# A change to a kernel

A Trainium2 kernel in Tile. Each change is traced through the code before it is run; then its result is given, and at the end why.

## The inputs

From the reference program:

~~~python
D_MODEL = 2048
BATCH = 1
SEQ = 512
DEPTH = 2
CHUNK = 64
EPS = 1e-6
NEG = -1e30
CONV_K = 4
HD_A = 128
W_A = D_MODEL // 2
H_A = W_A // HD_A
LOOKBACK = 8
BAND = (LOOKBACK + 1) * CHUNK
REL_MAX = 256
H_B = 4
W_B = D_MODEL // 2
HD_B = W_B // H_B
FORGET_BIAS = 3.0
W_C = D_MODEL // 2
N_BLK_C = 8
BLK_C = W_C // N_BLK_C
C_RG = 8.0
HD_D = 128
W_D = D_MODEL // 2
H_D = W_D // HD_D
EV_SIZES = (W_A, W_A, W_A, W_A, W_B, W_B, W_B, W_B, W_B, 2 * H_B)
OD_SIZES = (W_C, W_C, W_D, W_D, W_D, W_D, H_D, H_D)
EV_IN = sum(EV_SIZES)
OD_IN = sum(OD_SIZES)
W_EV = W_A + W_B
W_OD = W_C + W_D
N_EVEN = (DEPTH + 1) // 2
N_ODD = DEPTH // 2
kernel_name = "hybrid_chunkattn_mlstm_rglru_gdn"
_drawn_inputs = setup_inputs
def setup_inputs(seed: int = 0) -> dict:
    key = jax.random.key(seed)
    ks = jax.random.split(key, 24)
    f32 = jnp.float32
    ne, no = N_EVEN, N_ODD
    def nrm(k, shape, scale):
        return scale * jax.random.normal(k, shape, f32)
    x = nrm(ks[0], (BATCH, SEQ, D_MODEL), 1.0)
    ev_norm = 1.0 + nrm(ks[1], (ne, D_MODEL), 0.05)
    ev_w_in = nrm(ks[2], (ne, D_MODEL, EV_IN), D_MODEL ** -0.5)
    ev_if_bias = jnp.concatenate([nrm(ks[3], (ne, H_B), 0.1), FORGET_BIAS + nrm(ks[4], (ne, H_B), 0.5)], axis=-1)
    ev_qn_gain = 1.0 + nrm(ks[5], (ne, HD_A), 0.05)
    ev_kn_gain = 1.0 + nrm(ks[6], (ne, HD_A), 0.05)
    ev_rel_bias = nrm(ks[7], (ne, H_A, 2 * REL_MAX + 1), 0.2)
    ev_w_out = nrm(ks[8], (ne, W_EV, D_MODEL), W_EV ** -0.5)
    od_norm = 1.0 + nrm(ks[9], (no, D_MODEL), 0.05)
    od_w_in = nrm(ks[10], (no, D_MODEL, OD_IN), D_MODEL ** -0.5)
    od_conv_c_w = nrm(ks[11], (no, CONV_K, W_C), CONV_K ** -0.5)
    od_conv_c_b = nrm(ks[12], (no, W_C), 0.01)
    od_gate_w = nrm(ks[13], (no, N_BLK_C, BLK_C, 2 * BLK_C), BLK_C ** -0.5)
    od_gate_b = nrm(ks[14], (no, 2 * W_C), 0.1)
    a0 = jax.random.uniform(ks[15], (no, W_C), f32, minval=0.9, maxval=0.999)
    sig = a0 ** (1.0 / C_RG)
    od_lambda = jnp.log(sig) - jnp.log1p(-sig)
    od_conv_d_w = nrm(ks[16], (no, CONV_K, 3 * W_D), CONV_K ** -0.5)
    od_a_log = jnp.log(jax.random.uniform(ks[17], (no, H_D), f32, minval=1.0, maxval=16.0))
    u = jax.random.uniform(ks[18], (no, H_D), f32)
    dt = jnp.exp(np.log(0.001) + u * (np.log(0.1) - np.log(0.001)))
    od_dt_bias = dt + jnp.log(-jnp.expm1(-dt))
    od_onorm = 1.0 + nrm(ks[19], (no, HD_D), 0.05)
    od_w_out = nrm(ks[20], (no, W_OD, D_MODEL), W_OD ** -0.5)
    return {"x": x, "ev_norm": ev_norm, "ev_w_in": ev_w_in, "ev_if_bias": ev_if_bias, "ev_qn_gain": ev_qn_gain, "ev_kn_gain": ev_kn_gain, "ev_rel_bias": ev_rel_bias, "ev_w_out": ev_w_out, "od_norm": od_norm, "od_w_in": od_w_in, "od_conv_c_w": od_conv_c_w, "od_conv_c_b": od_conv_c_b, "od_gate_w": od_gate_w, "od_gate_b": od_gate_b, "od_lambda": od_lambda, "od_conv_d_w": od_conv_d_w, "od_a_log": od_a_log, "od_dt_bias": od_dt_bias, "od_onorm": od_onorm, "od_w_out": od_w_out}
def setup_inputs(seed=0):
    import zlib
    import numpy as np
    out = dict(_drawn_inputs(seed))
    spreads = {}
    factors = {'ev_qn_gain': 8.0,
     'ev_kn_gain': 8.0,
     'ev_rel_bias': 6.326,
     'od_conv_c_b': 3.801,
     'od_gate_b': 6.434,
     'od_onorm': 3.581}
    for name, (base, spread) in spreads.items():
        noise = np.random.default_rng([zlib.crc32(name.encode()), seed]).standard_normal(out[name].shape)
        drawn = base * np.exp(spread * noise) if base else spread * noise
        out[name] = jnp.asarray(drawn.astype(out[name].dtype))
    for name, factor in factors.items():
        out[name] = (out[name] * factor).astype(out[name].dtype)
    return out
~~~

## The kernel

This version passes the check below. Parts that the changes do not touch are left out, as marked.

~~~python
from collections import deque
from contextlib import ExitStack
import concourse.bass as bass
import concourse.tile as tile
from concourse import mybir
from concourse.masks import make_identity
F32 = mybir.dt.float32
F32R = mybir.dt.float32r
I32 = mybir.dt.int32
AF = mybir.ActivationFunctionType
ALU = mybir.AluOpType
AX = mybir.AxisListType
PSUM = bass.MemoryType.PSUM
P = 128
S = 512
# ... lines 16 to 26 left out
LEAD = 3
GROUP0 = 4
WARM = 11
EPS = 1e-6
NEG = -1e30
C_G0, C_G1, C_IFB, C_GQ, C_GK = 0, 16, 32, 33, 34
C_CW, C_CB, C_GBR, C_GBI, C_LAM = 35, 67, 75, 83, 91
C_DW, C_ALOG, C_DTB, C_ON = 99, 195, 196, 197
C_N = 198
Y0_ORDER = [t for i in range(4) for t in (8 + 2 * i, 9 + 2 * i, 2 * i, 2 * i + 1)]
Y1_ORDER = list(range(4)) + [8 + i for i in range(8)] + list(range(4, 8))
FIRST0 = [(0, n) for n in ("k0", "k1", "q0", "q1")] + [(1, "k0"), (1, "k1")]
STREAM0 = []
for _h in range(4):
    STREAM0 += [("p", [(_h, "k0"), (_h, "k1")])] * (_h > 1) + [("p", [(_h, "q0"), (_h, "q1")])] * (_h > 0)
    if _h % 2 == 0:
        STREAM0.append(("v", "v", _h // 2, (_h, _h + 1)))
    STREAM0 += [("p", [(2 * _h, "k"), (2 * _h, "q")]), ("p", [(_h, "o0"), (_h, "z0")]), ("p", [(_h, "o1"), (_h, "z1")])]
    if _h % 2 == 0:
        STREAM0.append(("v", "va", 2 + _h // 2, range(2 * _h, 2 * _h + 4)))
    STREAM0 += [("p", [(2 * _h + 1, "k"), (2 * _h + 1, "q")]), ("p", [(2 * _h, "z"), (2 * _h + 1, "z")])]
STREAM0.insert(-3, STREAM0.pop(-2))
# ... lines 49 to 55 stand in the diff
    "at.exp": 2, "at.sq": 2, "at.ss": 5, "at.sc": 5, "at.tr": 5, "at.pv": 3,
    "dk.silu": 5, "dk.tr": 7, "dk.kk": 5,
    "inv.z32": 4, "inv.t32": 2, "inv.z64": 4, "inv.t64": 2,
    "dh.kq": 5, "dh.vt": 1, "dh.first": 4, "dh.ks": 1, "dh.xr": 2, "dh.kv": 2, "dh.ss": 4,
    "lru.x": 2, "lru.g": 9,
}
class Net:
    def __init__(self, ctx, tc, a):
        self.tc, self.nc, self.a = tc, tc.nc, a
        nc = self.nc
        pool = lambda n, b, **k: ctx.enter_context(tc.tile_pool(name=n, bufs=b, **k))
        self.cp = pool("const", 1)
        self.actp = pool("act", 1)
        self.ep = pool("ev", 1)
        self.wp = pool("w", 1)
        self.pp = pool("pp", 4, space=PSUM)
        self.pm = pool("pm", 4, space=PSUM)
        self.dr = pool("dram", 1, space=bass.MemoryType.DRAM)
        self.n = 0
        self.cst = self.cp.tile([P, C_N], F32, name="cst")
        nc.sync.dma_start(self.cst, a["cst"])
        self.ident = self.cp.tile([P, P], F32, name="ident")
        make_identity(nc, self.ident)
        self.ones_r = self.cp.tile([P, P], F32R, name="ones_r")
        nc.scalar.activation(self.ones_r, self.ident, AF.Copy, bias=1.0, scale=0.0)
        self.ones = self.ones_r.bitcast(F32)
        self.zeros_r = self.cp.tile([P, P], F32R, name="zeros_r")
        nc.scalar.activation(self.zeros_r, self.ident, AF.Copy, scale=0.0)
        self.epsc = {}
        ps = self.psum("warm")
        for _ in range(WARM):
            nc.tensor.matmul(ps[:, :P], self.ident, self.ident, start=True, stop=True)
        self.x1d = self.dr.tile([KT, P, S], F32, name="x1d")
        self.units, self.ndma, self.nform, self.nsplit, self.nback = [], 0, 0, 0, 0
        self.jobs, self.active = deque(), []
# ... lines 91 to 97 stand in the diff
        return f"{s}{self.n}"
    def col(self, c, n=1):
        return self.cst[:, c : c + n]
    def bias_col(self, v):
        if v not in self.epsc:
            t = self.cp.tile([P, 1], F32, name=self.uid("bc"))
            self.nc.vector.memset(t, v)
            self.epsc[v] = t
        return self.epsc[v]
    def psum(self, label="pm"):
        return self.pm.tile([P, S], F32, tag="pm", name=self.uid(label.replace(".", "_") + "_"))
    def tmp(self, dtype=F32):
        return self.ep.tile([P, S], dtype, tag="tmp", name=self.uid("tmp"), bufs=TMPS)
    def ev(self, dtype=F32):
        return self.ep.tile([P, S + 4], dtype, tag="ev", name=self.uid("ev"), bufs=EVS)[:, :S]
    def ev2(self, dtype=F32):
        t = self.slot(dtype)
        return t[:, 0], t[:, 1]
    def small(self, n, w, tag="sm", bufs=8):
        return self.mp.tile([P, w], F32, tag=tag, name=self.uid(tag), bufs=bufs)[:n]
    def slot(self, dtype=F32):
        return self.actp.tile([P, 2, S], dtype, tag="act", name=self.uid("act"), bufs=SLOTS)
    def tiles(self, specs, group=1):
# ... lines 121 to 135 left out
        return self.wp.tile([P, KW, P], F32, tag="wr", name=self.uid("wr"), bufs=RAWS)
    def load(self, u):
# ... lines 138 to 142 left out
        if kind == "g":
            if k0 == 0:
                s["g"] = self.ev()
# ... lines 146 to 159 left out
    def form(self, s, f):
# ... lines 161 to 163 left out
        sub = lambda o, x, y: nc.vector.tensor_tensor(o, x, y, ALU.subtract)
# ... lines 165 to 173 left out
    def split_weights(self, u):
# ... lines 175 to 185 left out
        nc.scalar.activation(h, w, AF.Copy)
        nc.vector.tensor_tensor(l, w, h.bitcast(F32), ALU.subtract)
# ... lines 188 to 196 left out
    def run(self):
        nc = self.nc
        n = len(self.units)
        for u in range(n):
            while self.ndma < min(n, u + 5 + AHEAD):
                self.load(self.ndma)
                self.ndma += 1
            while self.nform < min(n, u + 1 + AHEAD + FORM):
                self.form(*self.units[self.nform])
                self.nform += 1
            while self.nsplit < min(n, u + 1 + AHEAD):
                self.split_weights(self.nsplit)
                self.nsplit += 1
            while self.nback < min(n, u + 1 + BACK):
# ... lines 211 to 219 left out
                s["ps"] = self.pp.tile([P, S], F32, tag="pp", name=self.uid("pp")) if s["i"] < 4 else self.psum()
# ... lines 221 to 232 left out
    def back(self, s, k0):
        for p in self.takes(s, k0):
            if p in self.spilt:
                self.t[p] = t = self.ev()
                self.nc.sync.dma_start(t, self.spilt.pop(p))
    def operands(self, s, k0, now):
        for act, k in self.takes(s, k0):
            while now and (act, k) not in self.x and (act, k) not in self.t:
# ... lines 241 to 243 left out
        if isinstance(k0, str):
            while now and len(self.xt.get(s["act"], ())) < SP:
                self.tick()
    def all_sums(self, act):
        self.xt[act] = []
        while (act, 0) not in self.full:
            yield
        yield from self.wait("sums." + act)
        for j in range(SP):
            while any((act, k) not in self.full for k in (2 * j, 2 * j + 1)):
# ... lines 254 to 256 left out
    def sums(self, act, j):
# ... lines 258 to 260 left out
        if gain is not None:
            t = self.tmp()
            nc.scalar.activation(t, b1, AF.Copy, scale=self.col(gain + 2 * j))
# ... lines 264 to 267 left out
        stt = lambda o, x, y: nc.vector.scalar_tensor_tensor(o, x, g, y, ALU.mult, ALU.subtract)
        nc.vector.tensor_tensor(f[:, 0], b1[:, H:], b1[:, :H], ALU.subtract)
# ... lines 270 to 274 left out
        nc.scalar.activation(h, f, AF.Copy)
        yield from self.wait("sums")
        nc.vector.tensor_tensor(l, f, h.bitcast(F32), ALU.subtract)
        return h, l
    def unit_pair(self, s, f):
# ... lines 280 to 285 left out
        if isinstance(f, str):
# ... lines 287 to 298 left out
            if f in "65":
                e = s["e" + f] = self.ep.tile([P, S], F32, tag="ee", name=self.uid("ee"), bufs=2)
                nc.scalar.activation(e, ps, AF.Copy)
# ... lines 302 to 310 left out
        ps = s["ab"[row]]
# ... lines 312 to 326 left out
            nc.tensor.matmul(s["ps"], self.zeros_r, self.x[s["act"], 0][:, 0], start=True, stop=False)
        ps = s["ps"]
# ... lines 329 to 338 left out
            s["ps"] = [self.pp.tile([P, S], F32, tag="pp", name=self.uid("pp")) for _ in range(4)]
        h, l = [w.rearrange("p k f -> p (k f)") for w in s.pop(k)]
        x = self.x[s["act"], k]
        for b, ps in enumerate(s["ps"]):
# ... lines 343 to 350 left out
    def tick(self):
        while len(self.active) < self.nact and self.jobs:
            self.active.append(self.jobs.popleft())
# ... lines 354 to 356 left out
    def drain(self):
        while self.active or self.jobs:
            self.tick()
    def scaled(self, t, ps, add, scale=1.0):
        nc = self.nc
        tt = nc.vector.tensor_tensor
        if add is None or not add[1]:
            c = S if add is None else H
            if scale == 1.0:
                tt(t[:, :c], ps[:, :c], self.rb[:, :c], ALU.mult)
            else:
                nc.vector.scalar_tensor_tensor(t[:, :c], ps[:, :c], scale, self.rb[:, :c], ALU.mult, ALU.mult)
        if add is not None:
            c = 0 if add[1] else H
            tt(t[:, c:], ps[:, c:], add[0][:, c:], ALU.add)
            if scale == 1.0:
                tt(t[:, c:], t[:, c:], self.rb[:, c:], ALU.mult)
            else:
                nc.vector.scalar_tensor_tensor(t[:, c:], t[:, c:], scale, self.rb[:, c:], ALU.mult, ALU.mult)
    def evict(self, key, scale=1.0):
        def done(ps, add=None):
            t = self.ev()
            self.scaled(t, ps, add, scale)
            self.t[key] = t
        return done
    def evict_pad(self, key):
        def done(ps):
            nc = self.nc
            t = self.ep.tile([P, S + 4], F32, tag="ev", name=self.uid("cv"), bufs=EVS)
# ... lines 386 to 389 left out
    def evict_tok(self, keys, rc):
        vd = self.dr.tile([4, P, S], F32, name=self.uid("vd"))
        def done(b, ps):
            t = self.ev()
            self.nc.scalar.activation(t, ps, AF.Copy, scale=self.rcol[:, rc + b : rc + b + 1])
            self.nc.gpsimd.dma_start(vd[b], t)
            if b == 3:
                for k in keys:
                    self.t[k] = vd
        return done
    def values(self, vd, f):
        nc = self.nc
        r = self.ev()
        nc.sync.dma_start(self.c4(r), vd[:, :, f : f + P].rearrange("b p c -> p b c"))
        yield from self.wait("vals")
        t = self.slot(F32R)
        nc.scalar.activation(t[:, 0], r, AF.Copy)
        yield
        nc.vector.tensor_tensor(t[:, 1], r, t[:, 0].bitcast(F32), ALU.subtract)
        return t
    def weighted(self, op, v, p):
        for j, (n, c, q) in enumerate(((0, 0, 0), (1, 0, P), (2, 0, 2 * P), (2, 2 * P, 2 * P))):
            vt = [v[:, i, j * P : j * P + P] for i in range(2)]
            self.product(op[:, q:], vt, [t[:, c : c + S - q] for t in p[n]], start=j == 0, stop=j == 3)
# ... lines 414 to 424 left out
    def wait(self, n):
        for _ in range(LAG[n] if isinstance(n, str) else n):
            yield
# ... lines 428 to 433 left out
    def take(self, *keys):
        while any(k not in self.t for k in keys):
            yield
        r = [self.t.pop(k) for k in keys]
        return r if len(r) > 1 else r[0]
    def split(self, act, k, src, gain=None):
# ... lines 440 to 446 left out
        if gain is None:
            nc.scalar.activation(h, src, AF.Copy)
            nc.vector.tensor_tensor(l, src, h.bitcast(F32), ALU.subtract)
        else:
            nc.scalar.activation(h, src, AF.Copy, scale=gain)
            nc.vector.scalar_tensor_tensor(l, src, gain, h.bitcast(F32), ALU.mult, ALU.subtract)
    def rsqrt(self, ps, scale, eps, newton=True, out=None):
        nc = self.nc
        y = self.tmp()
        nc.scalar.activation(y, ps, AF.Ln, bias=self.bias_col(eps), scale=scale)
        yield
        nc.scalar.activation(y, y, AF.Exp, scale=-0.5)
        if newton:
            x = self.tmp()
            nc.vector.tensor_scalar(x, ps, scale, eps, ALU.mult, ALU.add)
# ... lines 462 to 469 left out
    def parts(self, src, w=S):
        t = self.slot(F32R)
        h, l = t[:, 0, :w], t[:, 1, :w]
        self.nc.scalar.activation(h, src, AF.Copy)
        yield from self.wait("parts")
        self.nc.vector.tensor_tensor(l, src, h.bitcast(F32), ALU.subtract)
# ... lines 476 to 481 left out
    def part_sum(self, sq, label):
        nc = self.nc
        h, l = self.tmp(F32R), self.tmp(F32R)
        nc.scalar.activation(h, sq, AF.Copy)
        yield
        nc.vector.tensor_tensor(l, sq, h.bitcast(F32), ALU.subtract)
        yield from self.wait(label)
        ps = self.psum(label)
        nc.tensor.matmul(ps, self.ones_r, h, start=True, stop=False)
        nc.tensor.matmul(ps, self.ones_r, l, start=False, stop=True)
        return ps
    def rsqrt_cols(self, s):
        nc = self.nc
        w = s.shape[1]
        y, t = self.small(P, w), self.small(P, w)
        nc.vector.tensor_scalar(y.bitcast(I32), s.bitcast(I32), 1, None, ALU.arith_shift_right)
        nc.vector.tensor_scalar(y.bitcast(I32), y.bitcast(I32), -1, 0x5F3759DF, ALU.mult, ALU.add)
        for _ in range(3):
            nc.vector.tensor_tensor(t, y, y, ALU.mult)
            nc.vector.tensor_tensor(t, t, s, ALU.mult)
            nc.vector.tensor_scalar(t, t, -0.5, 1.5, ALU.mult, ALU.add)
            nc.vector.tensor_tensor(y, y, t, ALU.mult)
        return y
    def row_norm(self, acc):
        nc = self.nc
        ps = self.psum("row")
        nc.tensor.matmul(ps, self.ones, acc, start=True, stop=True)
        yield from self.rsqrt(ps, 1.0 / 2048, EPS, out=self.rb)
    def log1p_exp_neg_abs(self, z, n, w=S):
# ... lines 511 to 514 left out
        nc.scalar.activation(e, u, AF.Exp, scale=-1.0)
        yield from self.wait(2)
        nc.vector.tensor_scalar(u, e, 1.0, None, ALU.add)
        nc.vector.scalar_tensor_tensor(e, u, -1.0, e, ALU.add, ALU.subtract)
# ... lines 519 to 521 left out
        nc.vector.tensor_tensor(u, u, e, ALU.subtract)
        return u
    def gate_rows(self, ps):
        nc = self.nc
        g = self.ev()[:32]
# ... lines 527 to 532 left out
    def silu2(self, t):
        nc = self.nc
        th = self.tmp()
        nc.scalar.activation(th, t, AF.Tanh, scale=0.5)
# ... lines 537 to 539 left out
    def c4(self, t):
        return t.rearrange("p (c t) -> p c t", c=4)
    def col_bc(self, t):
        return t.unsqueeze(2).broadcast_to([P, 4, P])
    def mask_bc(self, t):
        return t.unsqueeze(1).broadcast_to([P, 4, P])
    def triangle(self, low, base=0):
        t = self.cp.tile([P, P], F32, name=self.uid("tri"))
        self.nc.gpsimd.memset(t, 0.0)
        self.nc.gpsimd.affine_select(t, t, [[1, P]], ALU.is_ge, low, base=base, channel_multiplier=-1)
        return t
    def layer0(self):
# ... lines 552 to 554 left out
        self.mp = self.phase.enter_context(self.tc.tile_pool(name="m0", bufs=1))
        self.rb = self.cp.tile([P, S], F32, name="rb")
        self.acc = self.cp.tile([P, S], F32, name="acc")
        self.tri = self.triangle(-NEG)
        gates = [(a["wg0"], "x0", self.keep("g0"))]
        ev = lambda h, n: self.evict((h, n), 1.0 / 16 if n[0] == "q" and len(n) > 1 else 1.0)
        first = [(a["wi0"][i], "x0", ev(*n)) for i, n in enumerate(FIRST0)]
# ... lines 562 to 575 left out
        for b in STREAM0:
            if b[0] == "v":
                keys = [(g, b[1]) for g in b[3]]
                self.tiles_tok(a["wv"][b[2]], "x0", self.evict_tok(keys, 4 if b[1] == "v" else 0))
            else:
                self.pairs([(a["ws0"][n], a["wd0"][n], "x0", [ev(*t) for t in b[1]])])
                n += 1
        self.jobs += [self.start0(raw), self.all_sums("x0")]
        for h in range(4):
            self.jobs += [self.mlstm_head(h), self.attn_head(2 * h), self.attn_head(2 * h + 1)]
        self.jobs += [self.all_sums("y0")]
        done = [self.residual0(m) for m in range(KT)]
        self.tiles([(a["wo0"][m], "y0", done[m]) for m in range(GROUP0)], GROUP0)
        self.pairs([(a["wso0"][i], a["wdo0"][i], "y0", done[m : m + 2]) for i, m in enumerate(range(GROUP0, KT, 2))])
    def start0(self, raw):
        nc = self.nc
        yield from self.wait("row0")
        for k in range(KT):
            q = self.tmp() if k else self.acc
            nc.gpsimd.tensor_tensor(q, raw[k], raw[k], ALU.mult)
            if k:
                nc.gpsimd.tensor_tensor(self.acc, self.acc, q, ALU.add)
            if k % 2:
                yield
        yield from self.row_norm(self.acc)
        yield from self.wait("rcol")
        ps = self.psum("rcol")
        for b in range(4):
            nc.tensor.transpose(ps[:, b : b + 1], self.rb[:1, b * P : b * P + P], self.ident[:1, :1])
        self.rcol = self.cp.tile([P, 8], F32, name="rcol")
        nc.vector.tensor_scalar(self.rcol[:, :4], ps[:, :4], 0.5, None, ALU.mult)
        nc.vector.tensor_scalar(self.rcol[:, 4:], ps[:, :4], 0.25, None, ALU.mult)
# ... lines 608 to 614 stand in the diff
        self.onh = self.cp.tile([P, 1], F32, name="onh")
        nc.vector.tensor_scalar(self.onh, self.col(C_ON), 0.5, None, ALU.mult)
    def residual0(self, m):
        def early():
            early.r = self.ev()
            self.nc.sync.dma_start(early.r, self.a["xT"][:, m, :])
        def done(ps, add=None):
            r = self.residual(early.r, ps, add)
            self.nc.sync.dma_start(self.x1d[m], r)
            if m < KT - 4:
                self.spilt["x1", m] = self.x1d[m]
            else:
                self.t["x1", m] = r
            self.active.append(self.squares(m, r))
        done.early = early
        return done
    def residual(self, r, ps, add):
        nc = self.nc
        if add is not None:
            c = 0 if add[1] else H
            nc.vector.tensor_tensor(r[:, c:], r[:, c:], add[0][:, c:], ALU.add)
        nc.vector.tensor_tensor(r, r, ps, ALU.add)
# ... lines 637 to 645 left out
    def mlstm_gates(self, g):
        nc = self.nc
        nc.vector.tensor_scalar(g, g, self.cst[:32, C_IFB : C_IFB + 1], None, ALU.add)
        lf = self.ev()
# ... lines 650 to 653 left out
        nc.vector.scalar_tensor_tensor(lf[:4], lf[:4], 0.0, l1p, ALU.min, ALU.subtract)
        one = self.tmp()
        nc.vector.memset(one[:4], 1.0)
        b = self.ev()[:4]
        nc.vector.tensor_tensor_scan(b, one[:4], lf[:4], 0.0, ALU.mult, ALU.add)
        c = self.ev()[:4]
        nc.vector.tensor_tensor(c, g[:4], b, ALU.subtract)
# ... lines 661 to 664 left out
        nc.scalar.activation(mt[:, 1], b, AF.Exp, scale=-1.0)
        self.rows0 = self.dr.tile([4, 2, S], F32, name="rows0")
# ... lines 667 to 671 left out
        self.ccol = self.mp.tile([P, 16], F32, name="ccol")
        nc.vector.tensor_copy(self.ccol, cp[:, :16])
        self.t["gates0"] = True
    def mlstm_head(self, h):
        nc, mp = self.nc, self.mp
        while "gates0" not in self.t:
            yield
        k2 = yield from self.take((h, "k0"), (h, "k1"))
# ... lines 680 to 682 left out
        q2 = yield from self.take((h, "q0"), (h, "q1"))
# ... lines 684 to 686 left out
        while self.turn < 3 * h:
# ... lines 688 to 692 left out
        nc.gpsimd.tensor_tensor(self.c4(md), self.c4(mb), self.mask_bc(self.tri), ALU.add)
        off = [0, 512, 896, 1280]
        pk = mp.tile([P, 1408], F32, tag="pk", name=self.uid("pk"), bufs=1)
        nc.gpsimd.memset(pk[:, 1152:1280], 0.0)
        yield from self.wait("ml.md")
        held = {}
        def decay(j):
            b = self.ccol[:, 4 * j + h : 4 * j + h + 1]
            nc.scalar.activation(pk[:, off[j] : off[j] + P], md[:, j * P : j * P + P], AF.Exp, bias=b, scale=-1.0)
            if j < 3:
                nc.scalar.activation(pk[:, off[j] + P : off[j] + S - j * P], mb[:, j * P + P :], AF.Exp, bias=b, scale=-1.0)
# ... lines 704 to 722 left out
        self.turn += 1
        tb = self.tmp()
        nc.sync.dma_start(tb, self.rows0[h, 1].partition_broadcast(P))
        vd = yield from self.take((h, "v"))
        yield from self.wait("ml.sum")
        den = yield from self.part_sum(sm, "ml.den")
        rd = self.ev()
# ... lines 730 to 733 left out
        for i in range(2):
# ... lines 735 to 738 left out
            hb = self.ev()
            nc.vector.tensor_tensor(hb, rd, ps, ALU.mult)
            o = yield from self.take((h, f"o{i}"))
            t = self.tmp()
            nc.scalar.activation(t, o, AF.Tanh, scale=0.5)
            nc.vector.scalar_tensor_tensor(hb, t, 1.0, hb, ALU.add, ALU.mult)
            z = yield from self.take((h, f"z{i}"))
# ... lines 746 to 749 left out
    def attn_head(self, h):
        nc, mp = self.nc, self.mp
        bt = self.ev()
        nc.sync.dma_start(bt, self.a["biasT"][h])
        nc.gpsimd.memset(bt[:64, 448:], NEG)
        gains = self.small(P, 2)
        nc.vector.tensor_scalar(gains[:, 0:1], self.col(C_GK), -1.0 / 256, None, ALU.mult)
        nc.vector.tensor_scalar(gains[:, 1:2], self.col(C_GQ), -(128.0 ** -0.5) / 256, None, ALU.mult)
        qk, ps = [], []
        for n in "kq":
            qk.append((yield from self.take((h, n))))
            sq = self.tmp()
            nc.scalar.activation(sq, qk[-1], AF.Square)
            ps.append((yield from self.part_sum(sq, "at.ss")))
        ys = self.ev2()
        for y, p in zip(ys, ps):
            nc.scalar.activation(y, p, AF.Ln, bias=self.bias_col(EPS), scale=1.0 / 128)
        yield from self.wait("at.exp")
        for y in ys:
            nc.scalar.activation(y, y, AF.Exp, scale=-0.5)
        yield from self.wait("at.sq")
# ... lines 771 to 775 left out
        for i, (x, y, p, t) in enumerate(zip(xs, ys, ps, qk)):
            nc.vector.scalar_tensor_tensor(x, p, 128 * EPS, x, ALU.add, ALU.mult)
# ... lines 778 to 783 left out
        while self.turn < h // 2 * 3 + h % 2 + 1:
            yield
        offq = [0, 128, 384, 768]
        pq = mp.tile([P, 1280], F32, tag="pk", name=self.uid("pq"), bufs=1)
        mx = mp.tile([P, 4, 4], F32, tag="mx", name=self.uid("mx"), bufs=2)
        rows = lambda b: pq[:, offq[b] : offq[b] + (b + 1) * P]
        held = {}
# ... lines 791 to 808 left out
        def exps(g):
            for b in g:
                nc.scalar.activation(rows(b), rows(b), AF.Exp, bias=mx[:, 1, b : b + 1], accum_out=mx[:, 2, b : b + 1])
# ... lines 812 to 824 left out
                nc.tensor.transpose(ps[:, 2 * P : 3 * P], self.zeros_r.bitcast(F32), self.ident)
            for j in (3, 2) if g == 2 else (g,):
                c = 3 * P * (j == 3)
                for b in range(3, j - 1, -1):
                    nc.tensor.transpose(ps[:, c + (b - j) * P :][:, :P], pq[:, offq[b] + j * P : offq[b] + j * P + P], self.ident)
        def high(g):
            nc.scalar.activation(pp[g][0][:, : wide(g)], held[g][:, : wide(g)], AF.Copy)
        def low(g):
            nc.vector.tensor_tensor(pp[g][1][:, : wide(g)], held.pop(g)[:, : wide(g)], pp[g][0][:, : wide(g)].bitcast(F32), ALU.subtract)
        yield from self.staged((2, 1, 0), turned, high, low)
        self.turn += 1
        v = yield from self.values((yield from self.take((h, "va"))), (h % 4) * P)
        yield from self.wait("at.pv")
        op = self.psum("at.pv")
        self.weighted(op, v, pp)
        z = yield from self.take((h, "z"))
        z = yield from self.silu2(z)
        nc.vector.tensor_tensor(z, z, op, ALU.mult)
        self.put("y0", h // 2 * 4 + 2 + h % 2, z)
    def layer1(self):
        nc, a = self.nc, self.a
        self.rows1 = self.dr.tile([8, S], F32, name="rows1")
# ... lines 847 to 852 stand in the diff
        add = lambda key, f: specs.append((a["wi1"][next(w)], "x1", f(key)))
        for h in range(8):
            add((h, "k"), self.evict_pad)
        for n in range(4):
            add((n, "x"), self.evict_pad)
            add((n, "zc"), self.evict)
        for h in range(8):
            add((h, "q"), self.evict_pad)
            add((h, "v"), self.evict_pad)
            add((h, "z"), self.evict)
        for n in range(4, 8):
            add((n, "x"), self.evict_pad)
            add((n, "zc"), self.evict)
# ... lines 866 to 872 stand in the diff
        for h in range(8):
            self.jobs += [self.inverse(h + 1)] if h < 7 else []
            self.jobs += [self.delta_head(h)]
        self.jobs += [self.lru_block(n) for n in range(4, 8)]
        self.jobs += [self.all_sums("y1")]
        done = [self.residual1(m) for m in range(KT)]
        self.tiles([(a["wo1"][m], "y1", done[m]) for m in range(GROUP0)], GROUP0)
        self.pairs([(a["wso1"][i], a["wdo1"][i], "y1", done[m : m + 2]) for i, m in enumerate(range(GROUP0, KT, 2))])
    def start1(self):
        while ("x1", KT - 1) not in self.t and ("x1", KT - 1) not in self.x:
            yield
        self.phase.close()
        self.mp = self.phase.enter_context(self.tc.tile_pool(name="m1", bufs=1))
# ... lines 886 to 892 stand in the diff
        yield from self.delta_gates(g)
    def residual1(self, m):
        def early():
            early.r = self.ev()
            self.nc.sync.dma_start(early.r, self.x1d[m])
        def done(ps, add=None):
            r = self.residual(early.r, ps, add)
            self.nc.scalar.dma_start(self.a["out"][m], r)
        done.early = early
        return done
    def lam_scale(self):
        nc = self.nc
        lam = self.cst[:, C_LAM : C_LAM + 8]
        l1p = yield from self.log1p_exp_neg_abs(lam, P, 8)
        t = self.small(P, 8)
        nc.vector.tensor_scalar(t, lam, -1.0, 0.0, ALU.mult, ALU.max)
        nc.vector.tensor_tensor(t, t, l1p, ALU.add)
        self.spl = self.cp.tile([P, 8], F32, name="spl")
        nc.vector.tensor_scalar(self.spl, t, -4.0, None, ALU.mult)
    def delta_gates(self, g):
        nc = self.nc
        ga, gb = g[:8], self.ev()[:16]
        nc.vector.tensor_copy(gb, g[:16])
        nc.vector.tensor_scalar(ga, ga, self.cst[:8, C_DTB : C_DTB + 1], None, ALU.add)
        ea = self.small(8, 1)
        nc.scalar.activation(ea, self.cst[:8, C_ALOG : C_ALOG + 1], AF.Exp)
# ... lines 919 to 922 left out
        keep = self.tmp()[:8]
        nc.vector.memset(keep, 1.0)
        nc.vector.memset(self.c4(keep)[:, :, 0:1], 0.0)
        dec = self.ev()[:8]
        nc.vector.tensor_tensor_scan(dec, keep, ga, 0.0, ALU.mult, ALU.add)
        nc.sync.dma_start(self.rows1, dec)
        d3 = self.c4(dec)
        ed, kd = self.tmp()[:8], self.tmp()[:8]
        nc.vector.tensor_tensor(self.c4(kd), d3[:, :, P - 1 : P].broadcast_to([8, 4, P]), d3, ALU.subtract)
        yield
        nc.scalar.activation(kd, kd, AF.Exp)
        nc.scalar.activation(ed, dec, AF.Exp)
        nc.scalar.activation(gb, gb, AF.Tanh, scale=0.5)
        yield from self.wait(2)
        nc.vector.tensor_scalar(gb, gb, 0.5, 0.5, ALU.mult, ALU.add)
        yield from self.wait("gate1")
        ps = self.psum("gate1")
        for i, t in enumerate((dec, ed, kd, gb)):
            n = t.shape[0]
            for c in range(4):
                nc.tensor.transpose(ps[:, i * 32 + c * n :][:, :n], t[:, c * P : c * P + P], self.ident[:n, :n])
# ... lines 944 to 949 stand in the diff
        t = self.ev() if out is None else out
        nc.scalar.activation(t, cv[:, 3 : S + 3], AF.Identity, bias=bias, scale=self.col(wcol + 3))
        yield from self.wait("conv")
        for j in range(3):
            nc.vector.scalar_tensor_tensor(t, cv[:, j : j + S], self.col(wcol + j), t, ALU.mult, ALU.add)
        return t
    def dec_bc(self, h):
# ... lines 957 to 971 stand in the diff
        yield from self.wait("dk.silu")
        yield from self.silu2(k)
        yield from self.wait("dk.tr")
        nc.gpsimd.dma_start(self.kfd[h], k)
# ... lines 976 to 1010 stand in the diff
        for h in range(8):
            yield from self.take((h, "u"))
        nu, x, t = [self.slot().rearrange("p u (a b) -> p (u a) b", b=32) for _ in range(3)]
        for b in range(4):
            for h in range(8):
                src = self.ud[h, 32 * b : 32 * b + 32].rearrange("s (c t) -> c s t", c=4)[:, :, 32 * b : 32 * b + 32]
                nc.sync.dma_start(nu[32 * b + 4 * h : 32 * b + 4 * h + 4], src)
        nc.gpsimd.memset(x, 0.0)
        nc.gpsimd.memset(x.rearrange("p s t -> p (s t)")[:, ::33], 1.0)
        yield from self.wait("sv")
        for s in range(30, -1, -1):
            n = 31 - s
            tt = t.rearrange("p a b -> p (a b)")[:, : n * n].rearrange("p (a b) -> p a b", a=n)
            nc.vector.tensor_tensor(
                tt,
                nu[:, s, s + 1 :].unsqueeze(1).broadcast_to([P, n, n]),
                x[:, s + 1 :, s + 1 :].rearrange("p j t -> p t j"),
                ALU.mult,
            )
            nc.vector.tensor_reduce(x[:, s, s + 1 :], tt, AX.X, ALU.add)
            yield from self.wait(1 + n * n // LAG['sv.n'])
        nc.sync.dma_start(self.xd, x)
        self.t["solved"] = True
        self.nact = 6
    def inverse(self, h):
        nc = self.nc
        while "solved" not in self.t or self.heads < h - 1:
            yield
        x, kd = self.ev2()
        nu, l = self.ev2()
        nc.sync.dma_start(nu, self.ud[h])
        nc.gpsimd.memset(x, 0.0)
        nu, x4, l4 = self.c4(nu), self.c4(x), self.c4(l)
        for b in range(4):
            src = self.xd[32 * b + 4 * h : 32 * b + 4 * h + 4].rearrange("c s t -> s c t")
# ... lines 1046 to 1052 stand in the diff
            zp = self.psum(f"inv.z{w}").rearrange("p (c t) -> p c t", c=4)
            z = self.c4(self.tmp())
            blk = [(slice(p0, p0 + w), slice(p0 + w, p0 + 2 * w)) for p0 in pairs]
            for a, b in blk:
                for c in range(4):
                    nc.tensor.matmul(zp[b, c, :w], nu[a, c, b], l4[a, c, a], start=True, stop=True)
            for a, b in blk:
                nc.vector.tensor_copy(z[b, :, :w], zp[b, :, :w])
            yield from self.wait(f"inv.t{w}")
            tp = self.psum(f"inv.t{w}").rearrange("p (c t) -> p c t", c=4)
            for a, b in blk:
                for c in range(4):
                    nc.tensor.matmul(tp[a, c, :w], z[b, c, :w], x4[b, c, b], start=True, stop=True)
            for a, b in blk:
                if w == 32 and a.start == 0:
                    nc.vector.tensor_copy(x4[a, :, b], tp[a, :, :w])
                    nc.vector.transpose(l4[b, :, a], x4[a, :, b])
                else:
                    nc.scalar.activation(x4[a, :, b], tp[a, :, :w], AF.Copy)
        self.t[h, "inv"] = x4, kd
    def delta_head(self, h):
        nc, mp = self.nc, self.mp
        cs = lambda t, c: t[:, c * P : c * P + P]
        while self.heads < h - 1:
            yield
        cq, cv = yield from self.take((h, "q"), (h, "v"))
# ... lines 1079 to 1094 stand in the diff
        ps = self.psum("dh.kq")
        for c in range(4):
            nc.tensor.matmul(cs(ps, c), cs(kf, c), cs(q, c), start=True, stop=True)
        nc.vector.tensor_tensor(att, att, ps, ALU.mult)
        nc.gpsimd.tensor_tensor(q, q, ed, ALU.mult)
        yield from self.wait("dh.vt")
        ps = self.psum("dh.vt")
# ... lines 1102 to 1108 stand in the diff
        yield from self.wait("dh.first")
        op = self.psum("dh.o")
        st = None
        for c in range(4):
            rt = cs(vt, c)
            if c:
                ps = self.psum("dh.ks")
                nc.tensor.matmul(ps[:, :P], cs(kf, c), st, start=True, stop=True)
                nc.tensor.matmul(cs(op, c), st, cs(q, c), start=True, stop=False)
                rt = self.small(P, P, "r", 6)
                nc.vector.scalar_tensor_tensor(rt, ps[:, :P], self.ncols[:, c, h : h + 1], cs(vt, c), ALU.mult, ALU.add)
                yield from self.wait("dh.xr")
# ... lines 1121 to 1127 stand in the diff
                nc.tensor.matmul(ps[:, :P], cs(kd, c), vn, start=True, stop=True)
                s2 = self.small(P, P, "r", 6)
                if c:
                    nc.vector.scalar_tensor_tensor(s2, st, ed[:, c * P + P - 1 : c * P + P], ps[:, :P], ALU.mult, ALU.add)
                else:
                    nc.vector.tensor_copy(s2, ps[:, :P])
                st = s2
            nc.tensor.matmul(cs(op, c), vn, cs(att, c), start=not c, stop=True)
            if c < 3:
                yield from self.wait("dh.ks")
        self.heads += 1
        o, sq = q, kf
        yield
        nc.scalar.activation(sq, op, AF.Square)
        nc.scalar.activation(o, op, AF.Copy)
        yield
        nc.vector.tensor_tensor(qs, qs, sq, ALU.add)
        ps = yield from self.part_sum(qs, "dh.ss")
        r = yield from self.rsqrt(ps, 1.0 / 128, 512 * EPS * EPS, False)
        nc.vector.scalar_tensor_tensor(o, o, self.onh, r, ALU.mult, ALU.mult)
        z = yield from self.silu2((yield from self.take((h, "z"))))
        nc.vector.tensor_tensor(o, o, z, ALU.mult)
        self.put("y1", 4 + h, o)
# ... lines 1151 to 1156 stand in the diff
        x = yield from self.conv(cv, C_CW + 4 * n, self.col(C_CB + n))
        nc.scalar.activation(gp[0], gw, AF.Copy)
        yield from self.wait("lru.x")
        xp = yield from self.parts(x)
        nc.vector.tensor_tensor(gp[1], gw, gp[0].bitcast(F32), ALU.subtract)
        yield from self.wait("lru.g")
# ... lines 1163 to 1168 stand in the diff
        nc.vector.tensor_scalar(la, la, 1.0, self.spl[:, n : n + 1], ALU.add, ALU.mult)
        nc.vector.scalar_tensor_tensor(x, ti, 1.0, x, ALU.add, ALU.mult)
        yield
        th, d = self.tmp(), ti
        nc.scalar.activation(th, la, AF.Tanh)
        nc.scalar.activation(d, la, AF.Exp, scale=2.0)
        nc.scalar.activation(la, la, AF.Exp)
        yield
        nc.vector.scalar_tensor_tensor(d, d, 1.0, th, ALU.add, ALU.mult)
        yield
        nc.scalar.activation(d, d, AF.Sqrt, scale=-1.0 / 16)
        yield
        nc.vector.tensor_tensor(x, x, d, ALU.mult)
        nc.vector.tensor_tensor_scan(x, la, x, 0.0, ALU.mult, ALU.add)
        z = yield from self.silu2((yield from self.take((n, "zc"))))
        nc.vector.tensor_tensor(z, z, x, ALU.mult)
        self.put("y1", n if n < 4 else 8 + n, z)
def net(ctx, tc, a):
    E = mybir.EngineType
    ctx.enter_context(tc.manual_schedule(engines={E.PE, E.DVE, E.Activation, E.Pool}))
    n = Net(ctx, tc, a)
    n.layer0()
# ... lines 1191 to 1194 left out
def host(inp):
# ... lines 1196 to 1199 left out
    def tiles(w, cols):
        t = w.reshape(KT, P, -1)
        return np.ascontiguousarray(np.stack([t[:, :, c : c + P].transpose(1, 0, 2) for c in cols]))
    def gate(w, where):
        t = np.zeros((P, KT, 32), np.float32)
        for col, at in where:
# ... lines 1206 to 1220 left out
    cols = [at(*t) for t in FIRST0]
    wt = w0.reshape(KT, P, -1).transpose(1, 0, 2)
    d["wv"] = np.ascontiguousarray(np.stack([wt[:, :, c : c + 512] for c in (vb, vb + 512, va, va + 512)]))
    d["wi0"] = tiles(w0, cols)
# ... lines 1225 to 1239 left out
    xc, zc, qd, kd, vd, zd, ap, bp = [1024 * i for i in range(6)] + [6144, 6152]
    cols = [kd + P * h for h in range(8)]
    for n in range(4):
        cols += [xc + P * n, zc + P * n]
    for h in range(8):
        cols += [qd + P * h, vd + P * h, zd + P * h]
    for n in range(4, 8):
        cols += [xc + P * n, zc + P * n]
    d["wi1"] = tiles(w1, cols)
# ... lines 1249 to 1282 left out
~~~

## The check

Each version is built for the chip and then run in the instruction-level simulator with its race detector on. The run must end, and the outputs must be finite and agree with the reference within bounds. A version can fail by a data race, a semaphore race, a deadlock, NaN or inf, wrong values, a read of memory that it has not written, or a refusal by the build. The simulator fills memory that was never written with NaN and refuses most reads of bytes that still belong to an earlier tile. Tile gives a tile its slot at its first write; tiles of one tag take their slots in the order in which the code first writes them, while other ready work may be reordered; a deadlock over slots is found when the kernel is built.

## Change 1, to the kernel above

~~~diff
--- before.py
+++ after.py
@@ -49,7 +49,7 @@
 LAG = {
     "row0": 20, "row1": 6, "rcol": 8, "gate0": 10, "gate1": 12, "gate.lf": 4, "parts": 1, "silu": 3, "rsqrt": 3,
     "sums": 1, "sums.x0": 40, "sums.y0": 14, "sums.y1": 10, "ml.sm": 2, "vals": 4,
-    "conv": 2, "gam": 8, "sv": 8,
+    "conv": 2, "gam": 5, "dk.db": 3, "dh.q": 6, "sv": 8,
     "sv.n": 300,
     "inv.tp": 12,
     "ml.mb": 3, "ml.md": 2, "ml.sum": 2, "ml.den": 4, "ml.pv": 3,
@@ -91,7 +91,7 @@
         self.t, self.x, self.raw, self.full, self.xt = {}, {}, {}, {}, {}
         self.yd = self.dr.tile([KT, P, S], F32, name="yd")
         self.spilt = {}
-        self.heads = self.turn = 0
+        self.heads = self.turn = self.lrus = 0
         self.paired = {"x0", "y0", "y1"}
     def uid(self, s):
         self.n += 1
@@ -608,7 +608,6 @@
         g = self.gate_rows((yield from self.take("g0")))
         yield from self.mlstm_gates(g)
         yield from self.lam_scale()
-        self.tri1 = self.triangle(-NEG, -1)
         yield from self.wait(4)
         self.hgb = self.cp.tile([P, 16], F32, name="hgb")
         nc.vector.tensor_scalar(self.hgb, self.cst[:, C_GBR : C_GBR + 16], 0.5, None, ALU.mult)
@@ -847,6 +846,7 @@
         self.ktd = self.dr.tile([8, P, S], F32, name="ktd")
         self.kfd = self.dr.tile([8, P, S], F32, name="kfd")
         self.ud = self.dr.tile([8, P, S], F32, name="ud")
+        self.gd = self.dr.tile([8, P, S], F32, name="gd")
         self.xd = self.dr.tile([P, 32, 32], F32, name="xd")
         specs = [(a["wg1"], "x1", self.keep("g1"))]
         w = iter(range(48))
@@ -866,7 +866,9 @@
         self.tiles(specs[:3], 3)
         self.tiles(specs[3:])
         self.jobs += [self.start1()]
-        self.jobs += [self.delta_keys(h) for h in range(8)]
+        self.jobs += [self.keys(h) for h in range(4)] + [self.key_norms(0)]
+        self.jobs += [f(h + 4 * i) for h in range(4) for i, f in ((1, self.keys), (0, self.couplings))]
+        self.jobs += [self.key_norms(4)] + [self.couplings(h) for h in range(4, 8)]
         self.jobs += [self.solve()]
         self.jobs += [self.lru_block(n) for n in range(4)]
         self.jobs += [self.inverse(0)]
@@ -886,7 +888,8 @@
         self.nact = 4
         self.cols = self.mp.tile([P, 4, 4, 8], F32, name="dcols")
         self.ncols = self.mp.tile([P, 4, 8], F32, name="ncols")
-        self.kcols = self.mp.tile([P, 8, 4, 4], F32, name="kcols")
+        self.ndec = self.mp.tile([P, 4, 8], F32, name="ndec")
+        self.kcols = self.mp.tile([P, 3, 8, 4], F32, name="kcols")
         yield from self.wait("row1")
         yield from self.row_norm(self.acc)
         g = self.gate_rows((yield from self.take("g1")))
@@ -944,6 +947,7 @@
         nc.vector.tensor_copy(self.cols[:, :3], ps[:, :96].rearrange("p (i c h) -> p i c h", i=3, c=4))
         nc.vector.tensor_copy(self.cols[:, 3], ps[:, 96:160].rearrange("p (c h) -> p c h", c=4)[:, :, 8:])
         nc.vector.tensor_scalar(self.ncols, self.cols[:, 1], -1.0, None, ALU.mult)
+        nc.vector.tensor_scalar(self.ndec, self.cols[:, 0], -1.0, None, ALU.mult)
         self.t["gates1"] = True
     def conv(self, cv, wcol, bias=0.0, out=None):
         nc = self.nc
@@ -957,15 +961,7 @@
         t = self.tmp()
         self.nc.sync.dma_start(t, self.rows1[h].partition_broadcast(P))
         return t
-    def gamma(self, h, db, g, tri):
-        nc = self.nc
-        yield
-        nc.gpsimd.tensor_tensor(self.c4(g), self.c4(db), self.mask_bc(tri), ALU.subtract)
-        nc.gpsimd.tensor_tensor(self.c4(g), self.c4(g), self.col_bc(self.cols[:, 0, :, h]), ALU.subtract)
-        yield from self.wait("gam")
-        nc.scalar.activation(g, g, AF.Exp)
-        yield
-    def delta_keys(self, h):
+    def keys(self, h):
         nc = self.nc
         cv = yield from self.take((h, "k"))
         k = yield from self.conv(cv, C_DW + 32 + 4 * h)
@@ -976,35 +972,49 @@
         ps = self.psum("dk.tr")
         for c in range(4):
             nc.tensor.transpose(ps[:, c * P : c * P + P], k[:, c * P : c * P + P], self.ident)
-        kt, g = self.ev(), self.ev()
+        kt = self.ev()
         sq = self.tmp()
         nc.scalar.activation(kt, ps, AF.Copy)
-        ss = self.small(P, 4)
         nc.scalar.activation(sq, kt, AF.Square)
-        db = self.dec_bc(h)
         yield from self.wait(2)
-        nc.vector.tensor_reduce(ss, self.c4(sq), AX.X, ALU.add)
+        nc.vector.tensor_reduce(self.kcols[:, 0, h], self.c4(sq), AX.X, ALU.add)
         nc.gpsimd.dma_start(self.ktd[h], kt)
+        self.t[h, "ss"] = True
+    def key_norms(self, h0):
+        nc = self.nc
+        yield from self.take(*((h, "ss") for h in range(h0, h0 + 4)))
         while "gates1" not in self.t:
             yield
-        nc.vector.tensor_scalar(ss, ss, 4 * EPS, None, ALU.add)
-        r = self.rsqrt_cols(ss)
-        kc = self.kcols[:, h]
-        nc.vector.tensor_copy(kc[:, 0], r)
-        nc.vector.scalar_tensor_tensor(kc[:, 1], ss, 0.5, r, ALU.mult, ALU.mult)
-        nc.vector.tensor_tensor(kc[:, 2], r, self.cols[:, 3, :, h], ALU.mult)
-        nc.vector.tensor_tensor(kc[:, 3], r, self.cols[:, 2, :, h], ALU.mult)
-        nb = self.small(P, 4)
-        nc.vector.scalar_tensor_tensor(nb, kc[:, 2], -1.0, r, ALU.mult, ALU.mult)
-        yield from self.gamma(h, db, g, self.tri1)
-        nc.gpsimd.tensor_tensor(self.c4(g), self.c4(g), self.col_bc(nb), ALU.mult)
+        half, b, nb = [self.kcols[:, i, h0 : h0 + 4] for i in range(3)]
+        flat = half.rearrange("p h c -> p (h c)")
+        nc.vector.tensor_scalar(flat, flat, 4 * EPS, None, ALU.add)
+        r = self.rsqrt_cols(flat).rearrange("p (h c) -> p h c", c=4)
+        nc.vector.tensor_tensor(b, r, r, ALU.mult)
+        nc.vector.scalar_tensor_tensor(half, half, 0.5, r, ALU.mult, ALU.mult)
+        nc.vector.tensor_tensor(b, b, self.cols[:, 3, :, h0 : h0 + 4].rearrange("p c h -> p h c"), ALU.mult)
+        nc.vector.tensor_scalar(nb, b, -1.0, None, ALU.mult)
+        for h in range(h0, h0 + 4):
+            self.t[h, "norms"] = True
+    def couplings(self, h):
+        nc = self.nc
+        yield from self.take((h, "norms"))
+        db, k, g = self.dec_bc(h), self.ev(), self.ev()
+        nc.sync.dma_start(k, self.kfd[h])
+        yield from self.wait("dk.db")
+        nc.gpsimd.tensor_tensor(self.c4(db), self.c4(db), self.mask_bc(self.tri), ALU.subtract)
+        yield from self.wait("gam")
+        for c in range(4):
+            nc.scalar.activation(self.c4(g)[:, c], self.c4(db)[:, c], AF.Exp, bias=self.ndec[:, c, h : h + 1])
+        nc.gpsimd.dma_start(self.gd[h], g)
         yield from self.wait("dk.kk")
         ps = self.psum("dk.kk")
+        u = db
         for c in range(4):
             kc = k[:, c * P : c * P + P]
             nc.tensor.matmul(ps[:, c * P : c * P + P], kc, kc, start=True, stop=True)
-        nc.vector.tensor_tensor(g, g, ps, ALU.mult)
-        nc.gpsimd.dma_start(self.ud[h], g)
+        for c in range(4):
+            nc.vector.scalar_tensor_tensor(self.c4(u)[:, c], self.c4(ps)[:, c], self.kcols[:, 2, h, c : c + 1], self.c4(g)[:, c], ALU.mult, ALU.mult)
+        nc.gpsimd.dma_start(self.ud[h], u)
         self.t[(h, "u")] = True
     def solve(self):
         nc = self.nc
@@ -1046,7 +1056,8 @@
             nc.sync.dma_start(x4[32 * b : 32 * b + 32, :, 32 * b : 32 * b + 32], src)
         nc.sync.dma_start(kd, self.ktd[h])
         yield from self.wait("inv.tp")
-        nc.gpsimd.tensor_tensor(self.c4(kd), self.c4(kd), self.col_bc(self.kcols[:, h, 3]), ALU.mult)
+        for c in range(4):
+            nc.scalar.activation(self.c4(kd)[:, c], self.c4(kd)[:, c], AF.Copy, scale=self.cols[:, 2, c, h : h + 1])
         nc.vector.transpose(l, x)
         for w, pairs in ((32, (0, 64)), (64, (0,))):
             yield from self.wait(f"inv.z{w}")
@@ -1079,16 +1090,12 @@
         (kf, qs), (q, v), (att, ed) = self.ev2(), self.ev2(), self.ev2()
         nc.sync.dma_start(kf, self.kfd[h])
         db = self.dec_bc(h)
-        kc = self.kcols[:, h]
+        nc.sync.dma_start(att, self.gd[h])
         q = yield from self.conv(cq, C_DW + 4 * h, out=q)
         nc.scalar.activation(ed, db, AF.Exp)
-        nc.gpsimd.tensor_tensor(self.c4(att), self.c4(db), self.mask_bc(self.tri), ALU.subtract)
-        nc.gpsimd.tensor_tensor(self.c4(att), self.c4(att), self.col_bc(self.cols[:, 0, :, h]), ALU.subtract)
         v = yield from self.conv(cv, C_DW + 64 + 4 * h, out=v)
-        yield from self.wait("gam")
-        nc.scalar.activation(att, att, AF.Exp)
+        yield from self.wait("dh.q")
         yield from self.silu2(q)
-        nc.gpsimd.tensor_tensor(self.c4(att), self.c4(att), self.col_bc(kc[:, 0]), ALU.mult)
         nc.scalar.activation(qs, q, AF.Square, scale=0.128)
         yield from self.silu2(v)
         yield from self.wait("dh.kq")
@@ -1102,7 +1109,7 @@
         for c in range(4):
             nc.tensor.transpose(cs(ps, c), cs(v, c), self.ident)
         vt = v
-        nc.vector.tensor_tensor(self.c4(vt), self.c4(ps), self.col_bc(kc[:, 1]), ALU.mult)
+        nc.vector.tensor_tensor(self.c4(vt), self.c4(ps), self.col_bc(self.kcols[:, 0, h]), ALU.mult)
         x4, kd = yield from self.take((h, "inv"))
         while self.heads < h:
             yield
@@ -1121,7 +1128,7 @@
             ps = self.psum("dh.xr")
             nc.tensor.matmul(ps[:, :P], x4[:, c], rt, start=True, stop=True)
             vn = self.small(P, P, "r", 6)
-            nc.vector.tensor_scalar(vn, ps[:, :P], kc[:, 2, c : c + 1], None, ALU.mult)
+            nc.vector.tensor_scalar(vn, ps[:, :P], self.kcols[:, 1, h, c : c + 1], None, ALU.mult)
             yield from self.wait("dh.kv")
             if c < 3:
                 ps = self.psum("dh.kv")
@@ -1151,6 +1158,8 @@
     def lru_block(self, n):
         nc = self.nc
         cv = yield from self.take((n, "x"))
+        while self.lrus < n:
+            yield
         gw = self.mp.tile([P, 256], F32, tag="gw", name=self.uid("gw"), bufs=1)
         gp = [self.mp.tile([P, 256], F32R, tag=t, name=self.uid(t), bufs=1) for t in ("gh", "gl")]
         nc.sync.dma_start(gw, self.a["gw"][n])
@@ -1163,6 +1172,7 @@
         r, i = self.psum("lru.r"), self.psum("lru.i")
         self.product(r, [t[:, :P] for t in gp], xp)
         self.product(i, [t[:, P:] for t in gp], xp)
+        self.lrus += 1
         la, ti = self.ev2()
         nc.scalar.activation(la, r, AF.Tanh, bias=self.hgb[:, n : n + 1], scale=0.5)
         nc.scalar.activation(ti, i, AF.Tanh, bias=self.hgb[:, 8 + n : 9 + n], scale=0.5)
~~~

### Trace

1. The diff in order.
   - LAG: "gam" 8→5; new "dk.db" and "dh.q".
   - `self.lrus` counter starts at 0.
   - `tri1` goes.
   - New DRAM tile `gd` [8,P,S].
   - Job list: `delta_keys` becomes `keys`, `key_norms`, `couplings`.
   - m1 pool: `ndec` [P,4,8]; `kcols` becomes [P,3,8,4].
   - `delta_gates` fills `ndec`.
   - `gamma` goes.
   - `keys` writes sums of squares into `kcols[:,0,h]`.
   - `key_norms` does four heads at once.
   - `couplings` builds the decay matrix on ACT, stores it to `gd`, and forms `u` in the `db` tmp.
   - `inverse` scales `kd` on ACT without the key norm.
   - `delta_head` loads `att` from `gd`, and rereads `kcols`.
   - `lru_block` takes turns.

2. Names. `couplings` waits "dk.db", "gam" and "dk.kk", all in LAG; `delta_head` waits "dh.q", present. No printed line still calls `gamma` or reads `tri1`; `dec_bc` and `col_bc` remain defined. Nothing is missing by name.

3. Does replacing the strict mask by `self.tri` spoil `u`? `triangle(-NEG)` keeps 0 where column minus partition is at least 0 and fills 1e30 elsewhere. With base −1 the diagonal was masked too. Now entry (s,s) of `g` is exp(0)=1, so `u` has a nonzero diagonal. Readers: `solve` reads `nu[:, s, s + 1 :]`; at s=30 this is column 31, at s=0 columns 1..31, never column s. `inverse` reads `nu[a, c, b]` with a=0:32, b=32:64, then 64:96 with 96:128, then 0:64 with 64:128. All are off-diagonal blocks above the diagonal. The diagonal is never read. In `delta_head` the inclusive mask is what `att` had before, so one matrix serves both.

4. The exponential. `db` holds dec[t] on every partition; Pool subtracts the mask, then ACT computes exp(in + bias) with `self.ndec[:, c, h : h + 1]`. `cols[:, :3]` is laid out (i,c,h) with i=0 being `dec`, so `ndec[:,c,h]` is −dec[s] for token s of chunk c. That gives exp(dec[t]−dec[s]), as before; masked entries are exp of about −1e30, hence 0, with no inf. The Trainium skill states that ScalarE takes bias as a [128,1] per-partition pointer. `ndec` is written one line before `gates1` is set, and `couplings` starts only after `key_norms`, which waits for `gates1`.

5. The algebra of the norms. Let r = rsqrt(ss+4eps), beta = cols[:,3]. Old: att row s times r, kd times r, vn = r·beta·X, nb = −beta·r². New: att and kd without r, vn scaled by `b` = r²·beta. So new vn = r·old vn, and att·vn and kd·vn are unchanged products. `vt` is scaled by half = 0.5·(ss+4eps)·r, the same as old `kc[:, 1]`. The state and `rt` are thus unchanged. `nb = -b` keeps the sign of `u`. The order within `key_norms` matters: flat is incremented, r is made from it, b uses r only, half is overwritten last with its own input. Consistent.

6. Shapes in `key_norms`. `half, b, nb` are each [P,4,4] in (h,c); flat merges to [P,16], contiguous because c has 4 elements and h stride 4. `rsqrt_cols` uses `s.shape[1]` = 16 and two "sm" tiles. `cols[:, 3, :, h0 : h0 + 4]` is (c,h), rearranged to (h,c). For h0=4 the slice is heads 4..7. First head: `kcols[:, 2, 0, c]` is chunk c; last: `kcols[:, 2, 7, c]`. Heads 4..7 being reduced do not overlap flat of heads 0..3. Indices hold.

7. Could `keys` touch `kcols` before it exists? It is created in `start1`, when the x1 residual is ready. `start1` stands ahead of every `keys` in the job queue, and `keys(0)` needs the evicted (0,"k"), which needs the last x1 piece in its product. It then passes "conv", "dk.silu", "dk.tr" and two more ticks before the reduce. The old code also called `small` in the same place. No early use is visible.

8. Does `delta_head` read `gd[h]` before it is written in program order? It has no explicit wait on `u`. Queue: couplings(4..7), solve, lru(0..3), inverse(0), inverse(1), delta_head(0). `nact` is 4. While couplings(7) is unfinished, solve, inverse(0) and inverse(1) cannot finish, so with couplings(7) they fill four places and delta_head(0) is not admitted. `nact` rises to 6 only at the end of `solve`, which took all eight (h,"u"). Every `gd` store is therefore emitted earlier, and the tracked DRAM dependence orders the loads. `kfd` is likewise stored in `keys` before "ss" is set.

9. Operands. The scalar_tensor_tensor in `couplings` has one PSUM tensor input, `ps`, one SBUF tensor and a [P,1] scalar, so the Trainium skill's limit of one PSUM tensor for VectorE is kept. Pool touches only SBUF there. ACT Copy with a [P,1] scale in place on `kd` is elementwise. `u = db` overwrites the tmp after all four exps read it; Tile orders that reuse. The DMAs are F32 to F32.

10. Slots. `keys` holds cv, conv output and kt, plus one tmp; the old job held those, g and db, the latter through the wait for gates1. `couplings` holds db as tmp for about 14 ticks and two ev tiles. With four active jobs this is at most four db tmps and eight ev tiles, against four db tmps and a larger ev holding before. The `db` tmp now lives until the `ud` store, longer in that stage. TMPS and EVS are in left-out lines; nothing printed shows the count exceeded. The PSUM tile `dk.kk` is written and read in one tick.

11. Job deadlock. key_norms(0) needs keys 0..3, ahead of it in the queue; couplings(0..3) need key_norms(0), ahead; key_norms(4) needs keys 4..7, all ahead. `lru_block(n)` waits for `lrus` to reach n, and block n−1 is always earlier; lru(0) passes at 0, lru(7) at 7. The increment follows the last matmuls reading gh and gl, so the bufs=1 tiles are reused in issue order. No circular wait.

12. Space: removal of `tri1` saves 512 bytes per partition, `kcols` shrinks from 512 to 384, `ndec` adds 128. There is no growth.

13. Weighing. The riskiest new access is the `att` load from `gd`, closed by the queue order and `solve`'s take of all `u`. The diagonal in `u` is closed by the slices of its readers. The residual risk is slot pressure from the longer-lived `db` and the changed job timing, possible but unsupported by printed lines. The forecast is that it passes.

Verdict before the run: it passes the check (chance of passing: 76 in 100).

### Result

The version passed the check. It also gave the right result on a Trainium2 chip.

## Why change 1 passed

A near version deadlocked:

~~~text
DeadlockException: Deadlock detected!
Tile gw1876_11796 (needed by I-11799, InstDMACopy from kernel.py::1163) is waiting for a slot of tag 'gw' of pool 'm1' (bufs=1); all of that tag's slots are held by gw1872_11790.
Tile wr1897_11908 (needed by I-11909, InstDMACopy from kernel.py::159) is waiting for a slot of tag 'wr' of pool 'w' (bufs=7); all of that tag's slots are held by wr1858_11661, wr1861_11679, wr1864_11706, wr1880_11802, wr1887_11836, wr1892_11862, wr1895_11885.
If the tiles on a line above must be live at the same time, raise bufs= for their tag or give some of them another tag.
  line 1284, in kernel: with tile.TileContext(nc) as tc:
~~~

From that version to this one:

~~~diff
--- before.py
+++ after.py
@@ -92,5 +92,5 @@
         self.yd = self.dr.tile([KT, P, S], F32, name="yd")
         self.spilt = {}
-        self.heads = self.turn = 0
+        self.heads = self.turn = self.lrus = 0
         self.paired = {"x0", "y0", "y1"}
     def uid(self, s):
@@ -1159,4 +1159,6 @@
         nc = self.nc
         cv = yield from self.take((n, "x"))
+        while self.lrus < n:
+            yield
         gw = self.mp.tile([P, 256], F32, tag="gw", name=self.uid("gw"), bufs=1)
         gp = [self.mp.tile([P, 256], F32R, tag=t, name=self.uid(t), bufs=1) for t in ("gh", "gl")]
@@ -1171,4 +1173,5 @@
         self.product(r, [t[:, :P] for t in gp], xp)
         self.product(i, [t[:, P:] for t in gp], xp)
+        self.lrus += 1
         la, ti = self.ev2()
         nc.scalar.activation(la, r, AF.Tanh, bias=self.hgb[:, n : n + 1], scale=0.5)
~~~

The easiest place to break was the single-buffered staging in `lru_block`. Tags "gw", "gh" and "gl" each have `bufs=1`, and several `lru_block` jobs can be active at once.

In the near version a block that had its `(n, "x")` allocated `gw` at once. Its load then needed the one slot, "held by gw1872_11790". That slot is freed only when the earlier block's last reader of `gw`, the subtract into `gp[1]`, has finished. That reader comes ticks later, after `conv` and the waits "lru.x" and "parts". A second block's first write of `gw` was emitted ahead of that subtract: between the names gw1872 and gw1876 there is room for three more, the first block's "gh", "gl" and `conv` output, and the subtract comes only after `parts` has named its slot. The weight stream also stood blocked with all 7 "wr" slots held. The message names the two waiting DMAs, not the whole cycle.

Here `while self.lrus < n: yield` stands before the `gw` tile, and `self.lrus += 1` comes after both `self.product` calls, the last uses of `gp`. Block n therefore emits its load only after every reader of block n−1's `gw`, `gh` and `gl` has been emitted. The counter cannot itself block forever: blocks 0 to 3 and then 4 to 7 are queued in rising order. The rule is in the message, and the `bufs=1` in the code.

The trace in hindsight. The forecast was right. Step 11 decided it: it ties `lrus` to the reuse of the `bufs=1` tiles and checks the first and last block, though step 13 then ranks the `gd` load as riskiest and leaves this place out. Step 10's "about 14 ticks" holds: the printed waits before the `u` store are "dk.db" 3, "gam" 5 and "dk.kk" 5, which make 13 yields and so 14 ticks with the first. Step 5's "half is overwritten last" is inexact: `b` is multiplied by `cols[:, 3]` and `nb` is written after it, but neither reads `half`, so the algebra stands. Step 7's "two more ticks" matches `self.wait(2)`. Step 10 rested on the left-out TMPS and EVS; the result settles that doubt, and the `gd` order of step 8.

To carry over. When a change reshuffles generator jobs that share `bufs=1` tags, check that one job's first write of the tag is emitted only after the previous job's last reader, and that the turn counter follows queue order.
